# A change to a kernel

A Trainium2 kernel in Tile for eight cores. Each change is traced through the code before it is run; then its result is given, and at the end why.

## The inputs

From the reference program:

~~~python
D_MODEL = 1024
BATCH = 1
SEQ = 1024
DEPTH = 2
H_DN = 4
DK_DN = 128
DV_DN = 128
DN_CONV = 4
DN_CHUNK = 64
H_FOX = 4
D_FOX = 128
D_DIFF = 64
H_DIFF = D_MODEL // (2 * D_DIFF)
ROPE_THETA = 10000.0
Q_BLOCK = 128
D_FF = 128 * ((8 * D_MODEL // 3 + 127) // 128)
FFN_CONV = 3
EPS = 1e-6
N_EVEN = (DEPTH + 1) // 2
N_ODD = DEPTH // 2
DN_QKV = H_DN * (2 * DK_DN + DV_DN)
EV_SIZES = (DN_QKV, H_DN * DV_DN, H_DN, H_DN, H_FOX * D_FOX, H_FOX * D_FOX, H_FOX * D_FOX, H_FOX)
EV_IN = DN_QKV + H_DN * DV_DN + 2 * H_DN + 3 * H_FOX * D_FOX + H_FOX
OD_IN = 3 * D_MODEL
kernel_name = 'hybrid_deltanet_fox_diffattn_convffn'
_drawn_inputs = setup_float32
def setup_float32(seed: int = 0) -> dict:
    key = jax.random.key(0)
    ks = jax.random.split(key, 20)
    f32 = jnp.float32
    nrm = lambda kk, shape, scale: jax.random.normal(kk, shape, f32) * scale
    dt = jnp.exp(jax.random.uniform(ks[5], (N_EVEN, H_DN), f32, math.log(1e-3), math.log(1e-1)))
    return {
        'x': nrm(ks[0], (BATCH, SEQ, D_MODEL), 1.0),
        'ev_norm_w': 1.0 + nrm(ks[1], (N_EVEN, D_MODEL), 0.02),
        'ev_w_in': nrm(ks[2], (N_EVEN, D_MODEL, EV_IN), D_MODEL ** -0.5),
        'dn_conv_w': nrm(ks[3], (N_EVEN, DN_CONV, DN_QKV), DN_CONV ** -0.5),
        'dn_a_log': jnp.log(jax.random.uniform(ks[4], (N_EVEN, H_DN), f32, 1.0, 16.0)),
        'dn_dt_bias': dt + jnp.log(-jnp.expm1(-dt)),
        'dn_norm_w': 1.0 + nrm(ks[6], (N_EVEN, DV_DN), 0.02),
        'fox_f_bias': 2.0 + nrm(ks[7], (N_EVEN, H_FOX), 0.5),
        'ev_w_out': nrm(ks[8], (N_EVEN, D_MODEL, D_MODEL), D_MODEL ** -0.5),
        'od_norm_w': 1.0 + nrm(ks[9], (N_ODD, D_MODEL), 0.02),
        'od_w_in': nrm(ks[10], (N_ODD, D_MODEL, OD_IN), D_MODEL ** -0.5),
        'diff_lambda': nrm(ks[11], (N_ODD, 4, D_DIFF), 0.1),
        'diff_subln_w': 1.0 + nrm(ks[12], (N_ODD, 2 * D_DIFF), 0.02),
        'od_w_out': nrm(ks[13], (N_ODD, D_MODEL, D_MODEL), D_MODEL ** -0.5),
        'ffn_norm_w': 1.0 + nrm(ks[14], (DEPTH, D_MODEL), 0.02),
        'ffn_w_up': nrm(ks[15], (DEPTH, D_MODEL, 2 * D_FF), D_MODEL ** -0.5),
        'ffn_conv_w': nrm(ks[16], (DEPTH, FFN_CONV, D_FF), FFN_CONV ** -0.5),
        'ffn_conv_b': nrm(ks[17], (DEPTH, D_FF), 0.02),
        'ffn_w_down': nrm(ks[18], (DEPTH, D_FF, D_MODEL), D_FF ** -0.5),
        'final_norm_w': 1.0 + nrm(ks[19], (D_MODEL,), 0.02),
    }
def setup_float32(seed=0):
    import zlib
    import numpy as np
    out = dict(_drawn_inputs(seed))
    spreads = {}
    factors = {'dn_norm_w': 5.028,
     'od_norm_w': 3.233,
     'diff_subln_w': 6.279,
     'ffn_norm_w': 2.696,
     'ffn_conv_b': 4.001,
     'final_norm_w': 2.837}
    for name, (base, spread) in spreads.items():
        noise = np.random.default_rng([zlib.crc32(name.encode()), seed]).standard_normal(out[name].shape)
        drawn = base * np.exp(spread * noise) if base else spread * noise
        out[name] = __import__('jax').numpy.asarray(drawn.astype(out[name].dtype))
    for name, factor in factors.items():
        out[name] = (out[name] * factor).astype(out[name].dtype)
    return out
def setup_inputs():
    return {k: jnp.asarray(v).astype(jnp.bfloat16) for k, v in setup_float32(0).items()}
~~~

## The kernel

This version passes the check below. Parts that the changes do not touch are left out, as marked.

~~~python
import math
import numpy as np
from concourse import bass, mybir
BF = mybir.dt.bfloat16
F16 = mybir.dt.float16
F32 = mybir.dt.float32
ALU = mybir.AluOpType
AF = mybir.ActivationFunctionType
AX = mybir.AxisListType.X
RG = [list(range(8))]
D = 1024
FF = 2816
FC = FF // 8
EPS = 1e-6
# ... lines 15 to 22 left out
def _constants():
    i = np.arange(128)
    ident = np.eye(128, dtype=np.float32)
    ones = np.ones((128, 128), np.float32)
    rot = np.zeros((128, 128), np.float32)
# ... lines 28 to 33 left out
    for l in range(7):
        jj, ii = i[:, None] >> l, i[None, :] >> l
        lev.append(((ii & 1) == 1) & (jj == ii - 1))
    c16 = np.concatenate([ident, ones, rot] + [m.astype(np.float32) for m in lev], axis=1)
    c32 = np.concatenate([ident, (i[:, None] <= i[None, :]).astype(np.float32), ones], axis=1)
# ... lines 39 to 45 stand in the diff
    return (
        c16.astype(np.float16),
        c32.astype(np.float32),
        _bf16(cbf),
        cs.astype(np.float16),
    )
class _Gate:
    def __init__(self, tc):
        self.tc = tc
    def __call__(self, dma, behind, order_only=False):
        self.tc.add_manual_dep(
            dma.ins,
            behind.ins.name,
# ... lines 59 to 64 left out
def kernel(tc, ins, outs):
    nc = tc.nc
    out = outs[0]
    V, S, G, T, SY = nc.vector, nc.scalar, nc.gpsimd, nc.tensor, nc.sync
    pid = nc.partition_id()
    head = pid // 2
# ... lines 71 to 74 left out
    cbf_d = nc.inline_tensor(cbf_np, name="cbf_const")
    cs_d = nc.inline_tensor(cs_np, name="cs_const")
    gate = _Gate(tc)
    from contextlib import ExitStack
    with ExitStack() as st:
        P = st.enter_context(tc.sbuf_pool(name="persist", bufs=1))
        W = st.enter_context(tc.sbuf_pool(name="work", bufs=2))
        st0 = ExitStack()
        L0 = st0.enter_context(tc.sbuf_pool(name="layer0", bufs=1))
        stA = ExitStack()
        PSA = stA.enter_context(tc.psum_pool(name="psuma", bufs=1))
        def psa(name="a", dt=F32, shape=(128, 512)):
            return PSA.tile(list(shape), dt, name=name, tag="a", bufs=4)
        def dump(ap):
            n = ap.free_size()
            dt_ = P.tile([128, n], BF, name="dbgt")
            V.tensor_copy(out=dt_[:], in_=ap)
            SY.dma_start(out=out[0].rearrange("(p a) d -> p (a d)", p=128)[:, 0:n], in_=dt_[:])
        epsd = P.tile([128, 1], F32, name="epsd")
        V.memset(epsd[:], EPS)
        warm_t = P.tile([128, 1], F32, name="warm_t")
        def act_table(func, after):
            n = after.shape[0]
            S.activation(out=warm_t[0:n, :], in_=after, func=func, scale=0.0, bias=epsd[0:n, :])
# ... lines 99 to 116 stand in the diff
            hn = W.tile([128, D], F16, name="hnrow", tag="hnrow", bufs=1)
            hT = W.tile([128, 8, 128], F16, name="hT" + name, tag="hT", bufs=1)
            V.tensor_scalar(out=hn[:, 0:512], in0=xap[:, 0:512], scalar1=r, scalar2=None, op0=ALU.mult)
            S.activation(out=hn[:, 512:1024], in_=xap[:, 512:1024], func=AF.Copy, scale=r)
            for g in range(2):
                p = ps("tp", F16, (128, 4, 128))
                for k in range(4):
                    T.transpose(p[:, k, :], hn[:, 512 * g + 128 * k : 512 * g + 128 * k + 128], ident)
                scale_t(hT, p, widx, 4 * g, 4)
            warm(ps("warm")[:, 0:512], 9, hn[:, 512:1024])
# ... lines 127 to 134 left out
        def out_proj(steps, wt, pc, widx=None, ps=None, pieces=None):
            count = {c: sum(len(g) for c_, g in steps if c_ == c) for c in range(2)}
            done = {0: 0, 1: 0}
            if widx is None:
                for c, grp in steps:
                    half_mm(c, grp, wt, pc, count, done)
                    if done[c] == count[c]:
                        sl = slice(512 * c, 512 * c + 512)
                        V.tensor_tensor(out=x32[:, sl], in0=pc[c], in1=x32[:, sl], op=ALU.add)
                return None
            hn = hn_tiles(pieces)
# ... lines 146 to 148 left out
            ss = W.tile([128, 4], F32, name="ss", tag="ss")
            junk = W.tile([128, 512], F16, name="junk", tag="junk", bufs=1)
            block = ExitStack()
            cc = block.enter_context(
                tc.collective(replica_groups=RG, shared_outs=[*hn, rr[:]], sems=len(hn) + 1)
            )
            for c, grp in steps:
                half_mm(c, grp, wt, pc, count, done)
                if done[c] < count[c]:
                    continue
                sl = slice(512 * c, 512 * c + 512)
                V.tensor_tensor(out=x16[:, sl], in0=pc[c], in1=x32[:, sl], op=ALU.add)
                p = ps("tp", F16, (128, 4, 128))
                for k in range(4):
                    T.transpose(p[:, k, :], x16[:, 512 * c + 128 * k : 512 * c + 128 * k + 128], ident)
                k0 = 0
                for g, n in enumerate(pieces):
                    if k0 // 4 == c:
                        scale_t(hT, p[:, k0 % 4 : k0 % 4 + n, :], widx, k0, n)
                        bcast(cc, g, hT[:, k0 : k0 + n, :], hn[g], repeat="R p k f -> S p R k f")
# ... lines 169 to 181 stand in the diff
                p = ps("rb", F32, (128, 128))
                rb = T.matmul(p[:], lhsT=ss[:, 3:4].to_broadcast([128, 128]), rhs=id32, start=True, stop=True)
                gate(rb, behind, order_only=True)
                V.tensor_copy(out=rs[:, 0:128], in_=p[:])
                bcast(cc, len(hn), rs[:], rr[:], repeat="R p f -> S p R f")
                block.close()
            return hn, rr, send_rstd
        def half_mm(c, grp, wt, pc, count, done):
            for l_, r_ in grp:
                T.matmul(pc[c], lhsT=l_, rhs=wt(r_, c), start=(done[c] == 0), stop=(done[c] == count[c] - 1))
# ... lines 192 to 195 left out
        def hn_tiles(pieces):
            hn = [W.tile([128, 8, 2, 128], F16, name=f"hn{g}", tag=f"hn{g}", bufs=1)[:] for g in range(2)]
            if len(pieces) == 3:
                return hn + [W.tile([128, 8, 4, 128], F16, name="hn2", tag="hn2", bufs=1)[:]]
# ... lines 200 to 206 left out
        def proj(outs_, hn, wfn, ks=range(8)):
            last = None
            for k in ks:
                for c, ap in outs_:
                    last = T.matmul(
                        ap, lhsT=wfn(k), rhs=at_k(hn, k)[:, 4 * c : 4 * c + 4, :], start=(k == 0), stop=(k == 7)
                    )
            return last
# ... lines 215 to 218 left out
        SY.dma_start(out=xb, in_=ins["x"][0])
        c16 = P.tile([128, 1280], F16, name="c16")
        SY.dma_start(out=c16[:, 0:128], in_=c16_d[:, 0:128])
        ident, ones16, rotm = c16[:, 0:128], c16[:, 128:256], c16[:, 256:384]
        lev = [c16[:, 384 + 128 * l : 512 + 128 * l] for l in range(7)]
        nw = P.tile([128, 4, 8], BF, name="nw")
        SY.dma_start(out=nw[:, 0, :], in_=ins["ev_norm_w"][0].rearrange("(k p) -> p k", p=128))
        evw = ins["ev_w_in"][0].rearrange("(k p) c -> p k c", p=128)
        w12 = L0.tile([128, 8, 12], BF, name="w12")
        SY.dma_start(out=w12[:, :, 0:8], in_=evw[:, :, 2048:2056])
        SY.dma_start(out=w12[:, :, 8:12], in_=evw[:, :, 3592:3596])
        brow = L0.tile([128, 12], BF, name="brow")
        V.memset(brow[:], 0.0)
        SY.dma_start(out=brow[:, 4:8], in_=ins["dn_dt_bias"][0].partition_broadcast(128))
        SY.dma_start(out=brow[:, 8:12], in_=ins["fox_f_bias"][0].partition_broadcast(128))
        wqkv = L0.tile([128, 8, 3, 128], BF, name="wqkv")
        def load_qkv(a):
            return SY.dma_start(
# ... lines 237 to 250 stand in the diff
        gall = L0.tile([128, 8, 12], F32, name="gall")
        with tc.collective(replica_groups=RG, shared_outs=[*hn, gall[:]], sems=5) as cc:
            gather_hn(cc, hT0, hn)
            pg = psa("pg", F32, (128, 12))
            for k in range(8):
                T.matmul(pg[:], lhsT=hT0[:, k, :], rhs=w12[:, k, :], start=(k == 0), stop=(k == 7))
            gt = L0.tile([128, 3, 12], F32, name="gt")
            V.tensor_tensor(out=gt[:, 0, :], in0=pg[:], in1=brow[:], op=ALU.add)
            V.tensor_scalar(out=gt[:, 0, 0:4], in0=gt[:, 0, 0:4], scalar1=-1.0, scalar2=None, op0=ALU.mult)
            V.tensor_scalar(out=gt[:, 0, 8:12], in0=gt[:, 0, 8:12], scalar1=-1.0, scalar2=None, op0=ALU.mult)
            S.activation(out=gt[:, 1, :], in_=gt[:, 0, :], func=AF.Softplus)
            gs_i = V.tensor_scalar(out=gt[:, 2, :], in0=gt[:, 1, :], scalar1=-1.0, scalar2=None, op0=ALU.mult)
            bcast(cc, 4, gt[:, 2, :], gall[:], repeat="R p c -> S p R c")
# ... lines 264 to 280 stand in the diff
        ld(out=dnw[:], in_=ins["dn_norm_w"][0].partition_broadcast(128))
        for a, nm_ in ((1, "ffn_norm_w"), (2, "od_norm_w"), (3, "ffn_norm_w")):
            ld(out=nw[:, a, :], in_=ins[nm_][a // 3 if a != 2 else 0].rearrange("(k p) -> p k", p=128))
        def load_wout(src, behind):
            t = P.tile([128, 8, D], BF, name="wout", tag="wout")
            s = src.rearrange("(k p) n -> p k n", p=128)
            for g in range(2):
                gate(SY.dma_start(out=t[:, 4 * g : 4 * g + 4, :], in_=s[:, 4 * g : 4 * g + 4, :]), behind)
            return t
        def load_wup(i, behind):
            t = P.tile([128, 8, 2, FC], BF, name="wup", tag="wup")
            src = ins["ffn_w_up"][i].rearrange("(k p) c -> p k c", p=128)
            for g in range(2):
                gate(SY.dma_start(out=t[:, :, g, :], in_=src[:, :, bass.ds(pid * FC + g * FF, FC)]), behind)
            return t
        def load_ffn_small(i, behind):
            cw = W.tile([128, 3, 4], BF, name="fcw", tag="fcw")
            src = ins["ffn_conv_w"][i].rearrange("t c -> c t")
# ... lines 299 to 304 left out
        def load_wdown(i, behind):
            t = P.tile([128, 8, 3, D], BF, name="wdown", tag="wdown")
            src = ins["ffn_w_down"][i].rearrange("(r q) n -> q r n", r=8)
# ... lines 308 to 329 left out
        def proj_v(dst, hn, wfn, ps, rr=None):
# ... lines 331 to 357 left out
        def deltanet():
            with ExitStack() as sa:
                A = sa.enter_context(tc.sbuf_pool(name="dn", bufs=1))
                PS0 = sa.enter_context(tc.psum_pool(name="psumd", bufs=1))
                def psc(name="c", dt=F32, shape=(128, 512)):
                    return PS0.tile(list(shape), dt, name=name, tag="c", bufs=2)
                def pse(name="e", dt=F32, shape=(128, 512)):
                    return PS0.tile(list(shape), dt, name=name, tag="e", bufs=3)
                def psf(name="f", dt=F32, shape=(128, 512)):
                    return PS0.tile(list(shape), dt, name=name, tag="f", bufs=3)
                gbeta = gate_col(A, 0)
                gdt = gate_col(A, 1)
# ... lines 370 to 487 stand in the diff
                    for g in range(2):
                        bs = slice(4 * g, 4 * g + 4)
                        if l == 0:
                            p0 = psc("pz0", F16, (128, 4, 128))
                            for b in range(4):
                                T.transpose(p0[:, b, :], ATls[:, 4 * g + b, :], ident)
                            V.tensor_tensor(out=X[:, bs, :], in0=idb, in1=p0[:], op=ALU.subtract)
                            V.tensor_tensor(out=XT[:, bs, :], in0=idb, in1=ATls[:, bs, :], op=ALU.subtract)
                            continue
                        def ev(t, odd):
                            return t[:, bs, :].rearrange("p b (n two s) -> p (b n) two s", two=2, s=s)[:, :, odd, :]
# ... lines 499 to 518 left out
                        for b in range(4):
                            T.matmul(
                                px[:, 1, 64 * b : 64 * b + 64],
                                lhsT=Zp[:, 4 * g + b, :],
                                rhs=ev1(XT, b, 1),
                                start=True,
                                stop=True,
                            )
                        if l < 6:
                            S.activation(out=ev(X, 0), in_=px[:, 0, :].rearrange("p (bn s) -> p bn s", s=s), func=AF.Copy)
# ... lines 529 to 550 stand in the diff
                    p = pse("tpk", F16, (128, 4, 128))
                    for b in range(4):
                        T.transpose(p[:, b, :], kT[:, 512 * g + 128 * b : 512 * g + 128 * b + 128], ident)
                    pv = pse("tpv", F16, (128, 4, 128))
                    for b in range(4):
                        T.transpose(
                            pv[:, b, :], vT[:, 512 * g + 128 * b : 512 * g + 128 * b + 128], ident
                        )
                    V.tensor_tensor(
                        out=Kbg[:, bs, 0:128], in0=p[:], in1=ecol[:, 0, bs].unsqueeze(2).to_broadcast([128, 4, 128]), op=ALU.mult
                    )
                    V.tensor_tensor(
                        out=KDQ[:, bs, 0:128], in0=p[:], in1=ecol[:, 1, bs].unsqueeze(2).to_broadcast([128, 4, 128]), op=ALU.mult
                    )
                    V.tensor_tensor(
                        out=Kbg[:, bs, 128:256], in0=pv[:], in1=ecol[:, 3, bs].unsqueeze(2).to_broadcast([128, 4, 128]), op=ALU.mult
# ... lines 567 to 591 stand in the diff
                qk_part(1)
                WU = A.tile([128, 8, 256], F16, name="WU")
                MT = A.tile([128, 8, 128], F16, name="MT")
                PT = A.tile([128, 8, 128], F16, name="PT")
                for g in range(4):
                    p = psc("pwu", F32, (128, 2, 256))
                    for b in range(2):
# ... lines 599 to 607 stand in the diff
                    S.activation(out=MT[:, bs, :], in_=p2[:, :, 0:128], func=AF.Copy, scale=-1.0)
                    V.tensor_tensor(out=PT[:, bs, :], in0=QgT[:, bs, :], in1=p2[:, :, 128:256], op=ALU.subtract)
                z_gate(A, psf)
                S16 = A.tile([128, 8, 128], F16, name="S16")
                S32 = A.tile([128, 2, 128], F32, name="S32")
                sq = A.tile([128, 128], F16, name="osq", tag="osq", bufs=2)
                so = A.tile([128, 3, 8], F32, name="so")
                po = [pse("po", F32, (128, 4, 128)) for _ in range(2)]
                for b in range(8):
                    o_ = po[b // 4][:, b % 4, :]
                    if b < 7:
                        p = psc("pst", F32, (128, 128))
                        T.matmul(p[:], lhsT=KDQ[:, b, 0:128], rhs=WU[:, b, 128:256], start=True, stop=(b == 0))
                        if b > 0:
                            T.matmul(p[:], lhsT=MT[:, b, :], rhs=S16[:, b, :], start=False, stop=True)
                            V.scalar_tensor_tensor(
                                out=S16[:, b + 1, :], in0=S32[:, b % 2, :], scalar=ecol[:, 2, b : b + 1], in1=p[:], op0=ALU.mult, op1=ALU.add
                            )
                            V.scalar_tensor_tensor(
                                out=S32[:, (b + 1) % 2, :], in0=S32[:, b % 2, :], scalar=ecol[:, 2, b : b + 1], in1=p[:], op0=ALU.mult, op1=ALU.add
                            )
                        else:
                            V.tensor_copy(out=S16[:, 1, :], in_=p[:])
                            S.activation(out=S32[:, 1, :], in_=p[:], func=AF.Copy)
# ... lines 632 to 640 stand in the diff
                        out=osend[:, bs, :], in0=po[g][:], in1=so[:, 2, bs].unsqueeze(2).to_broadcast([128, 4, 128]), op=ALU.mult
                    )
        def fox():
            with ExitStack() as sa:
                A = sa.enter_context(tc.sbuf_pool(name="fox", bufs=1))
                PS0 = sa.enter_context(tc.psum_pool(name="psumx", bufs=1))
                def psf(name="f", dt=F32, shape=(128, 512)):
                    return PS0.tile(list(shape), dt, name=name, tag="f", bufs=4)
                def pst0(name="t", dt=F32, shape=(128, 512)):
                    return PS0.tile(list(shape), dt, name=name, tag="t", bufs=2)
                def pso(name="o", dt=F32, shape=(128, 128)):
                    return PS0.tile(list(shape), dt, name=name, tag="o", bufs=2)
# ... lines 653 to 689 left out
                for i in range(7, -1, -1):
# ... lines 691 to 694 left out
                    for ch in range(nch):
# ... lines 696 to 701 left out
                        V.tensor_tensor_reduce(
# ... lines 703 to 705 left out
                            scale=1.0,
# ... lines 707 to 709 left out
                            accum_out=mx[:, i, ch : ch + 1],
# ... lines 711 to 745 left out
        V.tensor_tensor(out=og[:], in0=zs[:], in1=oh[:, :, 0, :], op=ALU.mult)
# ... lines 747 to 750 left out
        V.tensor_copy(out=ogT[:], in_=p[:])
# ... lines 752 to 760 left out
        def ffn(i, wup, cw, wdown, hnrr, on_gather=None, widx=None):
# ... lines 762 to 766 left out
            hn, rr, send_rstd = hnrr
# ... lines 768 to 770 left out
            gact = []
# ... lines 772 to 787 left out
            with tc.collective(replica_groups=RG, shared_outs=[h[:] for h in hr], sems=3) as cc:
                for t in range(3):
# ... lines 790 to 800 left out
                    S.activation(
                        out=a2[0:m, :], in_=gp[0:m, 2 : 2 + D], func=AF.Identity, scale=cf[0:m, t, 2:3], bias=cf[0:m, t, 3:4]
                    )
                    t1 = FP.tile([128, D], F16, name="t1", tag="t1")
                    t0 = FP.tile([128, D], F16, name="t0", tag="t0")
                    S.activation(out=t1[0:m, :], in_=gp[0:m, 1 : 1 + D], func=AF.Copy, scale=cf[0:m, t, 1:2])
                    V.tensor_scalar(out=t0[0:m, :], in0=gp[0:m, 0:D], scalar1=cf[0:m, t, 0:1], scalar2=None, op0=ALU.mult)
                    V.tensor_tensor(out=t1[0:m, :], in0=t1[0:m, :], in1=a2[0:m, :], op=ALU.add)
                    V.tensor_tensor(out=t1[0:m, :], in0=t1[0:m, :], in1=t0[0:m, :], op=ALU.add)
                    ga = FP.tile([128, D], F16, name=f"ga{t}", tag=f"ga{t}", bufs=1)
                    S.activation(out=ga[0:m, :], in_=t1[0:m, :], func=AF.Silu)
                    for c in range(2):
# ... lines 813 to 819 stand in the diff
                    if t == 2:
                        V.memset(hm[96:128, :, :], 0.0)
                    for c in range(2):
                        p = pst("pval") if t == 0 else pss("pval")
                        proj(
                            [(c, p[0:m, :])],
                            hn,
                            lambda k, t=t: wup[:, k, 1, 128 * t : 128 * t + tm[t]],
                        )
                        V.tensor_tensor(
                            out=hm[0:m, 4 * c : 4 * c + 4, :].rearrange("p a b -> p (a b)"),
                            in0=p[0:m, :],
                            in1=gact[t][0:m, 512 * c : 512 * c + 512],
# ... lines 833 to 836 left out
            res = out_proj(
# ... lines 838 to 841 left out
                ps=pss,
# ... lines 843 to 869 left out
        hn, rr, send_rstd = hnrr
# ... lines 871 to 886 left out
        for a in (1, 0):
# ... lines 888 to 890 left out
            for c in range(2):
                sl = slice(512 * c, 512 * c + 512)
# ... lines 893 to 906 left out
        gate(V.tensor_tensor(out=prd[:], in0=lv[:, :, 0, :], in1=lv[:, :, 1, :], op=ALU.mult), roped)
        lam = L1.tile([128, 4], F32, name="lam")
        V.tensor_reduce(out=lam[:, 0:2], in_=prd[:], axis=AX, op=ALU.add)
        S.activation(out=lam[:, 0:2], in_=lam[:, 0:2], func=AF.Exp)
        V.tensor_tensor(out=lam[:, 2:3], in0=lam[:, 1:2], in1=lam[:, 0:1], op=ALU.subtract)
        V.tensor_scalar(out=lam[:, 2:3], in0=lam[:, 2:3], scalar1=-LAMBDA_INIT, scalar2=None, op0=ALU.add)
        subf = L1.tile([128, 1], F32, name="subf")
        gate(V.tensor_scalar(out=subf[:], in0=subw[:, 0:1], scalar1=1.0 - LAMBDA_INIT, scalar2=None, op0=ALU.mult), roped)
# ... lines 915 to 917 left out
        V.tensor_copy(out=rcol[:], in_=rr[:, :, 128])
# ... lines 919 to 926 left out
        dn2 = L1.tile([128, 8, 2, 2], F32, name="dn2")
# ... lines 928 to 930 left out
        sso = L1.tile([128, 3, 8], F32, name="sso")
        for i in range(7, -1, -1):
# ... lines 933 to 935 left out
            E = L1.tile([128, 2, D], F16, name="E", tag="E", bufs=2)
            for m in range(2):
# ... lines 938 to 961 left out
                for ch, p in enumerate(pp):
                    S.activation(
                        out=E[:, m, n * ch : n * ch + n],
                        in_=p[:, 0:n],
                        func=AF.Exp,
                        scale=0.125,
# ... lines 968 to 975 stand in the diff
            V.tensor_scalar(
                out=rat[:, i : i + 1],
                in0=dn2[:, i, 0, 0:1],
                scalar1=rd2[:, i, 1:2],
# ... lines 980 to 983 left out
            V.tensor_scalar(out=E[:, 1, 0:N], in0=E[:, 1, 0:N], scalar1=rat[:, i : i + 1], scalar2=None, op0=ALU.mult)
            V.tensor_tensor(out=E[:, 0, 0:N], in0=E[:, 0, 0:N], in1=E[:, 1, 0:N], op=ALU.add)
            pt = pst("ptp", F16, (128, 8, 128))
            for j in range(i + 1):
                T.transpose(pt[:, j, :], E[:, 0, 128 * j : 128 * j + 128], ident)
            PdT = L1.tile([128, 8, 128], F16, name="PdT", tag="PdT", bufs=2)
            if i % 2:
                S.activation(out=PdT[:, 0 : i + 1, :], in_=pt[:, 0 : i + 1, :], func=AF.Copy)
            else:
                V.tensor_copy(out=PdT[:, 0 : i + 1, :], in_=pt[:, 0 : i + 1, :])
            po2 = pst("po2", F32, (128, 128))
            for j in range(i + 1):
                T.matmul(po2[:], lhsT=PdT[:, j, :], rhs=v2[:, j, :], start=(j == 0), stop=(j == i))
# ... lines 997 to 1004 stand in the diff
            bs = slice(4 * g, 4 * g + 4)
            V.tensor_tensor(
                out=on[:, bs, :], in0=oall[:, bs, :], in1=sso[:, 2, bs].unsqueeze(2).to_broadcast([128, 4, 128]), op=ALU.mult
            )
            p = pst("pon", F16, (128, 4, 128))
            for b in range(4):
                T.transpose(p[:, b, :], on[:, 4 * g + b, :], ident)
            if g == 0:
                V.tensor_scalar(out=onT[:, bs, :], in0=p[:], scalar1=subf[:], scalar2=None, op0=ALU.mult)
            else:
                S.activation(out=onT[:, bs, :], in_=p[:], func=AF.Copy, scale=subf[:])
# ... lines 1016 to 1021 left out
        hnrr = out_proj(
# ... lines 1023 to 1026 left out
            ps=pst,
# ... lines 1028 to 1039 left out
        with tc.collective(replica_groups=RG, shared_outs=ygs, sems=4) as cc:
            for g in range(4):
                sl = slice(256 * g, 256 * g + 256)
# ... lines 1043 to 1048 left out
~~~

## The check

Each version is built for the chip and then run in the instruction-level simulator with its race detector on. The run must end, and the outputs must be finite and agree with the reference within bounds. A version can fail by a data race, a semaphore race, a deadlock, NaN or inf, wrong values, a read of memory that it has not written, or a refusal by the build. The simulator fills memory that was never written with NaN and refuses most reads of bytes that still belong to an earlier tile. Tile gives a tile its slot at its first write; tiles of one tag take their slots in the order in which the code first writes them, while other ready work may be reordered; a deadlock over slots is found when the kernel is built. The race detector takes semaphore waits and drains, with what follows from them, as order. Queue order serves between TensorE's matmuls and transposes, except in the row-tile case below; on another engine it does not order a compute instruction's write after an earlier compute instruction's read, whatever the distance. It also counts as data races, when nothing orders them, two engines on one PSUM bank and 32-partition quadrant, reads included; two matmuls from different row tiles of one tiling mode into one bank and quadrant; and two Pool instructions in which different Q7 cores both read or both write the same 16 partitions, the cores being counted from each operand's start partition. A wait on an engine's compute instruction covers its earlier compute instructions. Most reads of SBUF or PSUM bytes last written under another tensor's name are refused, padding included.

## Change 1, to the kernel above

~~~diff
--- before.py
+++ after.py
@@ -39,7 +39,7 @@
     k, q = i[:, None], i[None, :]
     neg_incl = np.where(k <= q, 0.0, NEG)
     neg_strict = np.where(k < q, 0.0, NEG)
-    cbf = np.concatenate([ident, neg_incl, neg_strict, neg_incl.T, ones], axis=1)
+    cbf = np.concatenate([ident, neg_incl, neg_strict, neg_incl.T, ones, -ident], axis=1)
     inv = 1.0 / (10000.0 ** (np.arange(32, dtype=np.float32) * 2.0 / 64)).astype(np.float32)
     ang = inv[:, None].astype(np.float32) * np.arange(1024, dtype=np.float32)[None, :]
     cs = np.concatenate([np.tile(np.cos(ang), (4, 1)), np.tile(np.sin(ang), (4, 1))], axis=1)
@@ -99,18 +99,19 @@
         def bcast(cc, k, sendt, recvt, **kw):
             cc.remote_dma_broadcast_einops(recvt, sendt, remote_sem=cc.sems[k], **kw)
             cc.wait_inc(cc.sems[k], 16, acquire=[recvt])
+        def inv_sqrt(dst, src):
+            return G.tensor_scalar(out=dst, in0=src, scalar1=EPS, scalar2=-0.5, op0=ALU.add, op1=ALU.pow)
         def rstd_of(parts, n):
             ss = W.tile([128, 4], F32, name="ss", tag="ss")
             junk = W.tile([128, 512], F16, name="junk", tag="junk", bufs=1)
             for a, ap in enumerate(parts):
                 m = ap.free_size()
                 S.activation(
-                    out=junk[:, 0:m], in_=ap, func=AF.Square, scale=1.0 / 16.0, accum_out=ss[:, a : a + 1]
+                    out=junk[:, 0:m], in_=ap, func=AF.Square, scale=n**-0.5, accum_out=ss[:, a : a + 1]
                 )
             if len(parts) == 2:
                 V.tensor_tensor(out=ss[:, 0:1], in0=ss[:, 0:1], in1=ss[:, 1:2], op=ALU.add)
-            S.activation(out=ss[:, 2:3], in_=ss[:, 0:1], func=AF.Sqrt, scale=256.0 / n, bias=epsd[:])
-            V.reciprocal(out=ss[:, 3:4], in_=ss[:, 2:3])
+            inv_sqrt(ss[:, 3:4], ss[:, 0:1])
             return ss[:, 3:4]
         def norm_t(xap, widx, name, ps):
             r = rstd_of([xap[:, 0:512], xap[:, 512:1024]], D)
@@ -169,13 +170,12 @@
                     k0 += n
                 V.tensor_tensor(out=x32[:, sl], in0=pc[c], in1=x32[:, sl], op=ALU.add)
                 S.activation(
-                    out=junk[:], in_=x32[:, sl], func=AF.Square, scale=1.0 / 16.0, accum_out=ss[:, c : c + 1]
+                    out=junk[:], in_=x32[:, sl], func=AF.Square, scale=D**-0.5, accum_out=ss[:, c : c + 1]
                 )
             def send_rstd(ps, func, behind):
                 rs = W.tile([128, 132], F16, name="rs", tag="rs", bufs=1)
                 V.tensor_tensor(out=ss[:, 0:1], in0=ss[:, 0:1], in1=ss[:, 1:2], op=ALU.add)
-                S.activation(out=ss[:, 2:3], in_=ss[:, 0:1], func=AF.Sqrt, scale=256.0 / D, bias=epsd[:])
-                V.reciprocal(out=ss[:, 3:4], in_=ss[:, 2:3])
+                inv_sqrt(ss[:, 3:4], ss[:, 0:1])
                 act_table(func, ss[:, 3:4])
                 V.memset(rs[:, 128:132], 0.0)
                 V.tensor_copy(out=rs[:, 128:129], in_=ss[:, 3:4])
@@ -237,14 +237,16 @@
                 out=wqkv[:, :, a, :], in_=evw[:, :, bass.ds(head * 128 + half * 2056 + 512 * a, 128)]
             )
         load_qkv(1)
-        cbf = P.tile([128, 640], BF, name="cbf")
-        idbf, neg_incl, neg_strict, neg_qk, onesbf = (cbf[:, 128 * a : 128 * a + 128] for a in range(5))
+        cbf = P.tile([128, 768], BF, name="cbf")
+        idbf, neg_incl, neg_strict, neg_qk, onesbf, negid = (cbf[:, 128 * a : 128 * a + 128] for a in range(6))
         SY.dma_start(out=cbf[:, 0:128], in_=cbf_d[:, 0:128])
         cwt = L0.tile([128, 3, 4], BF, name="cwt")
         V.memset(cwt[:], 0.0)
         dcw = ins["dn_conv_w"][0].rearrange("t c -> c t")
-        SY.dma_start(out=cwt[:, 1, :], in_=dcw[bass.ds(head * 128 + 512, 128), :])
-        act_table(AF.Sqrt, epsd[:])
+        for a in (1, 0, 2):
+            SY.dma_start(out=cwt[:, a, :], in_=dcw[bass.ds(head * 128 + 512 * a, 128), :])
+        alog = L0.tile([128, 4], BF, name="alog")
+        SY.dma_start(out=alog[:], in_=ins["dn_a_log"][0].partition_broadcast(128))
         x32 = P.tile([128, D], F32, name="x32")
         hT0 = norm_t(xb, 0, "0", psa)
         hn = hn_tiles((2, 2, 2, 2))
@@ -264,17 +266,13 @@
         V.tensor_copy(out=x32[:], in_=xb)
         def ld(**kw):
             return gate(SY.dma_start(**kw), gs_i)
-        gate(load_qkv(0), gs_i)
         c32 = P.tile([128, 384], F32, name="c32")
         ld(out=c32[:], in_=c32_d[:, :])
         id32, ucum, ones32 = c32[:, 0:128], c32[:, 128:256], c32[:, 256:384]
         ld(out=c16[:, 128:1280], in_=c16_d[:, 128:1280])
-        ld(out=cbf[:, 128:640], in_=cbf_d[:, 128:640])
-        alog = L0.tile([128, 4], BF, name="alog")
-        ld(out=alog[:], in_=ins["dn_a_log"][0].partition_broadcast(128))
+        ld(out=cbf[:, 128:768], in_=cbf_d[:, 128:768])
+        gate(load_qkv(0), gs_i)
         gate(load_qkv(2), gs_i)
-        for a in (0, 2):
-            ld(out=cwt[:, a, :], in_=dcw[bass.ds(head * 128 + 512 * a, 128), :])
         wz = L0.tile([128, 8, 512], BF, name="wz")
         ld(out=wz[:], in_=evw[:, :, 1536:2048])
         dnw = L0.tile([128, 128], BF, name="dnw")
@@ -370,118 +368,128 @@
                 pk_ = [psf(f"pdn{c}") for c in range(2)]
                 proj([(0, pk_[0][:]), (1, pk_[1][:])], hn, lambda k: wqkv[:, k, 1, :])
                 cwf = A.tile([128, 3, 4], F32, name="cwf")
+                V.tensor_copy(out=cwf[:], in_=cwt[:])
                 dg = A.tile([128, 3, 4, 128], BF, name="dg", tag="dg")
-                def silu_half(dst, p, shape):
-                    th = A.tile([128, 512], F32, name="th", tag="E", bufs=2)
-                    m = shape[0]
-                    S.activation(out=th[0:m, :], in_=p, func=AF.Tanh)
-                    return V.scalar_tensor_tensor(out=dst, in0=th[0:m, :], scalar=1.0, in1=p, op0=ALU.add, op1=ALU.mult)
-                def conv_silu(a, m, p):
-                    V.tensor_copy(out=cwf[:, a, :], in_=cwt[:, a, :])
+                def diag(a):
                     for t in range(4):
                         V.tensor_scalar(
                             out=dg[:, a, t, :], in0=idbf, scalar1=cwf[:, a, t : t + 1], scalar2=0.5, op0=ALU.mult, op1=ALU.mult
                         )
+                def silu_half(dst, p):
+                    th = A.tile([128, 512], F32, name="th", tag="th", bufs=2)
+                    S.activation(out=th[:], in_=p, func=AF.Tanh)
+                    return V.scalar_tensor_tensor(out=dst, in0=th[:], scalar=1.0, in1=p, op0=ALU.add, op1=ALU.mult)
+                def conv_silu(a, p, norm):
                     pad = A.tile([128, 3 + D], F16, name=f"pad{a}", tag="pad", bufs=2)
                     V.memset(pad[:, 0:3], 0.0)
                     sil = A.tile([128, D], F16, name=f"sil{a}")
                     for c in range(2):
-                        if c == 0:
-                            S.activation(out=pad[0:m, 3 + 512 * c : 515 + 512 * c], in_=p[c][0:m, :], func=AF.Copy)
-                        else:
-                            V.tensor_copy(out=pad[0:m, 3 + 512 * c : 515 + 512 * c], in_=p[c][0:m, :])
+                        sl = slice(512 * c, 512 * c + 512)
+                        S.activation(out=pad[:, 3 + 512 * c : 515 + 512 * c], in_=p[c][:], func=AF.Copy)
                         pc = psf("pconv")
                         for t in range(4):
                             T.matmul(
-                                pc[0:m, :],
-                                lhsT=dg[0:m, a, t, 0:m],
-                                rhs=pad[0:m, 512 * c + t : 512 * c + t + 512],
+                                pc[:],
+                                lhsT=dg[:, a, t, :],
+                                rhs=pad[:, 512 * c + t : 512 * c + t + 512],
                                 start=(t == 0),
                                 stop=(t == 3),
                             )
-                        silu_half(sil[0:m, 512 * c : 512 * c + 512], pc[0:m, :], (m, 512))
+                        silu_half(sil[:, sl], pc[:])
+                        if norm is not None:
+                            sq = A.tile([128, 512], BF, name="sq", tag="sq", bufs=2)
+                            V.tensor_tensor(out=sq[:], in0=sil[:, sl], in1=sil[:, sl], op=ALU.mult)
+                            pn = pse("pn", F32, (128, 4))
+                            for b in range(4):
+                                T.matmul(
+                                    pn[:, b : b + 1],
+                                    lhsT=sq[:, 128 * b : 128 * b + 128],
+                                    rhs=onesbf[:, 0:1],
+                                    start=True,
+                                    stop=True,
+                                )
+                            V.tensor_scalar(
+                                out=norm[:, 0, 4 * c : 4 * c + 4], in0=pn[:], scalar1=EPS, scalar2=None, op0=ALU.add
+                            )
+                            V.reciprocal(out=norm[:, 1, 4 * c : 4 * c + 4], in_=norm[:, 0, 4 * c : 4 * c + 4])
                     return sil
                 act_table(AF.Tanh, kcol)
-                kT = conv_silu(1, 128, pk_)
-                lnr = A.tile([128, 2, 8], F32, name="lnr")
-                def ln_norm(a, src, ps):
-                    psq = ps("psq", F32, (128, 8))
-                    sq = A.tile([128, D], F16, name="sq", tag="pad", bufs=2)
-                    for c in range(2):
-                        sl = slice(512 * c, 512 * c + 512)
-                        V.tensor_tensor(out=sq[:, sl], in0=src[:, sl], in1=src[:, sl], op=ALU.mult)
-                    for b in range(8):
-                        T.matmul(
-                            psq[:, b : b + 1], lhsT=sq[:, 128 * b : 128 * b + 128], rhs=ones16[:, 0:1], start=True, stop=True
-                        )
-                    i_ = S.activation(out=lnr[:, a, :], in_=psq[:], func=AF.Ln, bias=epsd[:])
-                    V.tensor_scalar(out=lnr[:, a, :], in0=lnr[:, a, :], scalar1=-0.5, scalar2=None, op0=ALU.mult)
-                    return i_
-                act_table(AF.Ln, kT[:, 1023:1024])
-                lnk = ln_norm(0, kT, psc)
+                diag(1)
                 ea = A.tile([128, 4], F32, name="ea")
-                gate(S.activation(out=ea[:], in_=alog[:], func=AF.Exp), lnk)
+                S.activation(out=ea[:], in_=alog[:], func=AF.Exp)
                 pcs = pse("pcs", F32, (128, 2, 8))
                 V.tensor_scalar(
                     out=gdt[:], in0=gdt[:], scalar1=ea[:, bass.ds(head, 1)], scalar2=-500.0, op0=ALU.mult, op1=ALU.max
                 )
                 T.matmul(pcs[:, 0, :], lhsT=ucum, rhs=gdt[:], start=True, stop=True)
                 T.matmul(pcs[:, 1, :], lhsT=ones32, rhs=gdt[:], start=True, stop=True)
-                col = A.tile([128, 8, 8], F32, name="col")
+                col = A.tile([128, 5, 8], F32, name="col")
                 V.tensor_copy(out=col[:, 0:2, :], in_=pcs[:, 0:2, :])
                 V.tensor_tensor(out=col[:, 3, :], in0=col[:, 0, :], in1=gbeta[:], op=ALU.add)
-                V.tensor_tensor(out=col[:, 3, :], in0=col[:, 3, :], in1=lnr[:, 0, :], op=ALU.add)
-                V.tensor_tensor(out=col[:, 5, :], in0=lnr[:, 0, :], in1=col[:, 0, :], op=ALU.subtract)
-                V.tensor_tensor(out=col[:, 7, :], in0=col[:, 1, :], in1=col[:, 5, :], op=ALU.add)
-                ecol = A.tile([128, 4, 8], F32, name="ecol")
-                def row_bcast(p, src, g, mask=None):
+                hl = A.tile([128, 3, 2, 8], F16, name="hl")
+                def split(a, src):
+                    V.tensor_copy(out=hl[:, a, 0, :], in_=col[:, src, :])
+                    V.tensor_tensor(out=hl[:, a, 1, :], in0=col[:, src, :], in1=hl[:, a, 0, :], op=ALU.subtract)
+                split(0, 0)
+                split(1, 3)
+                V.tensor_scalar(out=col[:, 4, :], in0=col[:, 0, :], scalar1=-0.5 * math.log(128.0), scalar2=None, op0=ALU.add)
+                split(2, 4)
+                V.tensor_tensor(out=col[:, 2, :], in0=col[:, 1, :], in1=col[:, 0, :], op=ALU.subtract)
+                def decay(dst, a, g, mask=None):
+                    p = pse("prow", F32, (128, 4, 128))
                     for b in range(4):
-                        for a in range(2):
+                        bb = 4 * g + b
+                        for h in range(2):
                             T.matmul(
                                 p[:, b, :],
-                                lhsT=hl[:, src - 3, a, 4 * g + b : 4 * g + b + 1].to_broadcast([128, 128]),
+                                lhsT=hl[:, a, h, bb : bb + 1].to_broadcast([128, 128]),
                                 rhs=ident,
-                                start=(a == 0),
-                                stop=(a == 1 and mask is None),
+                                start=(h == 0),
+                                stop=(h == 1 and mask is None),
                             )
                         if mask is not None:
+                            for h in range(2):
+                                T.matmul(
+                                    p[:, b, :], lhsT=negid, rhs=hl[:, 0, h, bb : bb + 1].to_broadcast([128, 128]), start=False, stop=False
+                                )
                             T.matmul(p[:, b, :], lhsT=idbf, rhs=mask, start=False, stop=True)
-                hl = A.tile([128, 2, 2, 8], F16, name="hl")
-                def split(src):
-                    V.tensor_copy(out=hl[:, src - 3, 0, :], in_=col[:, src, :])
-                    V.tensor_tensor(out=hl[:, src - 3, 1, :], in0=col[:, src, :], in1=hl[:, src - 3, 0, :], op=ALU.subtract)
-                split(3)
-                def exp_bias(p, dst, g):
-                    for b in range(4):
-                        S.activation(
-                            out=dst[:, b, :], in_=p[:, b, :], func=AF.Exp, bias=col[:, 5, 4 * g + b : 4 * g + b + 1]
-                        )
+                    S.activation(out=dst, in_=p[:], func=AF.Exp)
                 AT = A.tile([128, 8, 128], F16, name="AT")
                 Kbg = A.tile([128, 8, 256], F16, name="Kbg")
                 KDQ = A.tile([128, 8, 256], F16, name="KDQ")
+                Zps = {}
+                def fill_zp(l):
+                    Zps[l] = A.tile([128, 8, 128], F16, name=f"Zp{l}", tag="Zp", bufs=4)
+                    G.tensor_copy(out=Zps[l][:], in_=ident.unsqueeze(1).to_broadcast([128, 8, 128]))
+                for l in range(1, 5):
+                    fill_zp(l)
+                E1 = [A.tile([128, 4, 128], F16, name=f"E1{g}") for g in range(2)]
+                for g in range(2):
+                    decay(E1[g][:], 1, g, neg_strict)
+                nk = A.tile([128, 4, 8], F32, name="nk")
+                nq = A.tile([128, 2, 8], F32, name="nq")
+                kT = conv_silu(1, pk_, nk)
                 for g in range(2):
                     bs = slice(4 * g, 4 * g + 4)
-                    p = pse("prow", F32, (128, 4, 128))
-                    row_bcast(p, 3, g, neg_strict)
-                    E1 = A.tile([128, 4, 128], F32, name="E1", tag="E", bufs=2)
-                    exp_bias(p, E1, g)
                     pk = psc("pkk", F32, (128, 4, 128))
                     for b in range(4):
                         kb = kT[:, 512 * g + 128 * b : 512 * g + 128 * b + 128]
                         T.matmul(pk[:, b, :], lhsT=kb, rhs=kb, start=True, stop=True)
-                    V.tensor_tensor(out=AT[:, bs, :], in0=pk[:], in1=E1[:], op=ALU.mult)
+                    for b in range(4):
+                        bb = 4 * g + b
+                        V.scalar_tensor_tensor(
+                            out=AT[:, bb, :], in0=pk[:, b, :], scalar=nk[:, 1, bb : bb + 1], in1=E1[g][:, b, :], op0=ALU.mult, op1=ALU.mult
+                        )
                 idb = ident.unsqueeze(1).to_broadcast([128, 4, 128])
                 X = A.tile([128, 8, 128], F16, name="X")
                 XT = A.tile([128, 8, 128], F16, name="XT")
                 def level(l):
                     s = 1 << l
-                    ATls = A.tile([128, 8, 128], F16, name="ATl", tag="ATl", bufs=2)
-                    if l:
-                        Zp = A.tile([128, 8, 128], F16, name="Zp", tag="Zp", bufs=3)
-                        G.tensor_copy(out=Zp[:], in_=ident.unsqueeze(1).to_broadcast([128, 8, 128]))
+                    ATls = A.tile([128, 8, 128], F16, name="ATl", tag="ATl", bufs=4)
+                    Zp = Zps.get(l)
                     for g in range(2):
                         bs = slice(4 * g, 4 * g + 4)
-                        eng = V if l < 4 else G
+                        eng = V if l < 3 else G
                         eng.tensor_tensor(
                             out=ATls[:, bs, :], in0=AT[:, bs, :], in1=lev[l].unsqueeze(1).to_broadcast([128, 4, 128]), op=ALU.mult
                         )
@@ -529,22 +537,32 @@
                         S.activation(out=ev(XT, 1), in_=px[:, 1, :].rearrange("p (bn s) -> p bn s", s=s), func=AF.Copy)
                 for l in range(7):
                     level(l)
-                p = [psf(f"pdn{c}") for c in range(2)]
-                for c in range(2):
-                    proj([(c, p[c][:])], hn, lambda k: wqkv[:, k, 0, :])
-                qT = conv_silu(0, 128, p)
-                p = [psf(f"pdn{c}") for c in range(2)]
-                for c in range(2):
-                    proj([(c, p[c][:])], hn, lambda k: wqkv[:, k, 2, :])
-                vT = conv_silu(2, 128, p)
-                lnq = ln_norm(1, qT, pse)
-                V.scalar_tensor_tensor(
-                    out=col[:, 4, :], in0=col[:, 0, :], scalar=-0.5 * math.log(128.0), in1=lnr[:, 1, :], op0=ALU.add, op1=ALU.add
-                )
-                S.activation(out=ecol[:, 0, :], in_=col[:, 3, :], func=AF.Exp)
-                S.activation(out=ecol[:, 1, :], in_=col[:, 7, :], func=AF.Exp)
-                S.activation(out=ecol[:, 2, :], in_=col[:, 1, :], func=AF.Exp)
-                gate(S.activation(out=ecol[:, 3, :], in_=gbeta[:], func=AF.Exp), lnk)
+                    if l in (1, 2):
+                        fill_zp(l + 4)
+                ecol = A.tile([128, 4, 8], F32, name="ecol")
+                for a, src in enumerate((col[:, 3, :], col[:, 2, :], col[:, 1, :], gbeta[:])):
+                    S.activation(out=ecol[:, a, :], in_=src, func=AF.Exp)
+                eqs = [A.tile([128, 4, 128], F16, name=f"eq{g}") for g in range(2)]
+                E2 = [A.tile([128, 4, 128], F16, name=f"E2{g}") for g in range(2)]
+                for a, e_ in ((2, -0.5), (3, 0.5)):
+                    G.tensor_scalar(out=nk[:, a, :], in0=nk[:, 0, :], scalar1=e_, scalar2=None, op0=ALU.pow)
+                V.tensor_tensor(out=ecol[:, 1, :], in0=ecol[:, 1, :], in1=nk[:, 2, :], op=ALU.mult)
+                V.tensor_tensor(out=ecol[:, 3, :], in0=ecol[:, 3, :], in1=nk[:, 3, :], op=ALU.mult)
+                for g in range(2):
+                    decay(eqs[g][:], 2, g)
+                    decay(E2[g][:], 2, g, neg_incl)
+                    G.tensor_tensor(
+                        out=E2[g][:], in0=E2[g][:], in1=nk[:, 2, 4 * g : 4 * g + 4].unsqueeze(2).to_broadcast([128, 4, 128]), op=ALU.mult
+                    )
+                for a in (0, 2):
+                    diag(a)
+                    p = [psf(f"pdn{c}") for c in range(2)]
+                    for c in range(2):
+                        proj([(c, p[c][:])], hn, lambda k: wqkv[:, k, a, :])
+                    if a == 0:
+                        qT = conv_silu(0, p, nq)
+                    else:
+                        vT = conv_silu(2, p, None)
                 QgT = A.tile([128, 8, 128], F16, name="QgT")
                 def token_major(g):
                     bs = slice(4 * g, 4 * g + 4)
@@ -567,25 +585,17 @@
                     )
                 def qk_part(g):
                     bs = slice(4 * g, 4 * g + 4)
-                    p = pse("prow", F32, (128, 4, 128))
-                    row_bcast(p, 4, g)
-                    eq = A.tile([128, 4, 128], F16, name="eq", tag="eq", bufs=1)
-                    E2 = A.tile([128, 4, 128], F32, name="E2", tag="E", bufs=2)
-                    S.activation(out=eq[:], in_=p[:], func=AF.Exp)
-                    V.tensor_tensor(out=E2[:], in0=p[:], in1=neg_incl.unsqueeze(1).to_broadcast([128, 4, 128]), op=ALU.add)
-                    exp_bias(E2, E2, g)
                     V.tensor_tensor(
                         out=QgT[:, bs, :],
                         in0=qT[:, 512 * g : 512 * g + 512].rearrange("p (b c) -> p b c", b=4),
-                        in1=eq[:],
+                        in1=eqs[g][:],
                         op=ALU.mult,
                     )
                     pq = pse("pqk", F32, (128, 4, 128))
                     for b in range(4):
                         sl = slice(512 * g + 128 * b, 512 * g + 128 * b + 128)
                         T.matmul(pq[:, b, :], lhsT=kT[:, sl], rhs=qT[:, sl], start=True, stop=True)
-                    V.tensor_tensor(out=KDQ[:, bs, 128:256], in0=pq[:], in1=E2[:], op=ALU.mult)
-                split(4)
+                    V.tensor_tensor(out=KDQ[:, bs, 128:256], in0=pq[:], in1=E2[g][:], op=ALU.mult)
                 token_major(0)
                 token_major(1)
                 qk_part(0)
@@ -599,9 +609,14 @@
                         T.matmul(p[:, b, 0:256], lhsT=XT[:, 2 * g + b, :], rhs=Kbg[:, 2 * g + b, :], start=True, stop=True)
                     bs = slice(2 * g, 2 * g + 2)
                     if g % 2:
-                        V.tensor_copy(out=WU[:, bs, :], in_=p[:, :, 0:256])
+                        V.tensor_tensor(
+                            out=WU[:, bs, :], in0=p[:], in1=nk[:, 2, bs].unsqueeze(2).to_broadcast([128, 2, 256]), op=ALU.mult
+                        )
                     else:
-                        S.activation(out=WU[:, bs, :], in_=p[:, :, 0:256], func=AF.Copy)
+                        for b in range(2):
+                            S.activation(
+                                out=WU[:, 2 * g + b, :], in_=p[:, b, :], func=AF.Copy, scale=nk[:, 2, 2 * g + b : 2 * g + b + 1]
+                            )
                     p2 = pse("pmp", F32, (128, 2, 256))
                     for b in range(2):
                         T.matmul(p2[:, b, :], lhsT=WU[:, 2 * g + b, 0:128], rhs=KDQ[:, 2 * g + b, :], start=True, stop=True)
@@ -632,9 +647,9 @@
                     if b > 0:
                         T.matmul(o_, lhsT=PT[:, b, :], rhs=S16[:, b, :], start=True, stop=False)
                     T.matmul(o_, lhsT=KDQ[:, b, 128:256], rhs=WU[:, b, 128:256], start=(b == 0), stop=True)
-                    S.activation(out=sq[:], in_=o_, func=AF.Square, accum_out=so[:, 0, b : b + 1])
-                S.activation(out=so[:, 1, :], in_=so[:, 0, :], func=AF.Sqrt, scale=1.0 / 128, bias=epsd[:])
-                V.reciprocal(out=so[:, 2, :], in_=so[:, 1, :])
+                    S.activation(out=sq[:], in_=o_, func=AF.Square, scale=128.0**-0.5, accum_out=so[:, 0, b : b + 1])
+                V.scalar_tensor_tensor(out=so[:, 1, :], in0=nq[:, 0, :], scalar=EPS, in1=so[:, 0, :], op0=ALU.mult, op1=ALU.add)
+                G.tensor_scalar(out=so[:, 2, :], in0=so[:, 1, :], scalar1=-0.5, scalar2=None, op0=ALU.pow)
                 for g in range(2):
                     bs = slice(4 * g, 4 * g + 4)
                     V.tensor_tensor(
@@ -813,7 +828,6 @@
                         g4 = ga[0:m, 512 * c : 512 * c + 512].rearrange("p (b f) -> p b f", b=4)
                         V.tensor_tensor(out=g4, in0=g4, in1=rrow[c][0:m], op=ALU.mult)
                     gact.append(ga)
-                act_table(AF.Sqrt, gact[2][0:96, 0:1])
                 for t in range(3):
                     m = tm[t]
                     hm = FP.tile([128, 8, 128], F16, name="hm", tag="hm")
@@ -968,8 +982,6 @@
                         bias=nm2[:, i, m : m + 1],
                         accum_out=dn2[:, i, m, ch : ch + 1],
                     )
-            if i == 0:
-                act_table(AF.Sqrt, dn2[:, 0, 1, 0:1])
             if nch == 2:
                 V.tensor_tensor(out=dn2[:, i, :, 0], in0=dn2[:, i, :, 0], in1=dn2[:, i, :, 1], op=ALU.add)
             V.reciprocal(out=rd2[:, i, :], in_=dn2[:, i, :, 0])
@@ -997,8 +1009,8 @@
             osq = L1.tile([128, 128], F16, name="osq", tag="osq", bufs=2)
             S.activation(out=osq[:], in_=po2[:], func=AF.Square, scale=rd2[:, i, 0:1], accum_out=sso[:, 0, i : i + 1])
             V.tensor_scalar(out=oall[:, i, :], in0=po2[:], scalar1=rd2[:, i, 0:1], scalar2=None, op0=ALU.mult)
-        S.activation(out=sso[:, 1, :], in_=sso[:, 0, :], func=AF.Sqrt, scale=1.0 / 128, bias=epsd[:])
-        V.reciprocal(out=sso[:, 2, :], in_=sso[:, 1, :])
+        V.tensor_scalar(out=sso[:, 1, :], in0=sso[:, 0, :], scalar1=1.0 / 128, scalar2=None, op0=ALU.mult)
+        inv_sqrt(sso[:, 2, :], sso[:, 1, :])
         on = L1.tile([128, 8, 128], F16, name="on")
         onT = L1.tile([128, 8, 128], F16, name="onT")
         for g in range(2):
~~~

### Trace

1. Hunks in order.
 - Constants: cbf grows from 5 to 6 blocks of 128 by `-ident`.
 - Norms: `inv_sqrt` on Pool replaces Sqrt plus reciprocal in `rstd_of` and `send_rstd`. The Square scale becomes n**-0.5, and `ss[:, 2:3]` falls out of use.
 - Loads: cbf is 768 wide; all three cwt slices and alog load early; `load_qkv(0)` moves later.
 - deltanet: new conv/norm, `decay` through PE, tiles E1, E2, eqs, nk, nq, th, sq; Zp bufs 3 to 4, ATl 2 to 4; Ln removed.
 - Tail: WU scaled by `nk[:, 2]`, and `so` from nq.
 - FFN and layer 1: two Sqrt preloads dropped; `sso` goes through `inv_sqrt`.

2. cbf. Are all 768 columns written before use? `cbf[:, 0:128]` loads early and `ld(out=cbf[:, 128:768]...)` fills the rest. Blocks: ident 0, neg_incl 128, neg_strict 256, transpose 384, ones 512, -ident 640. `range(6)` unpacks six names in that order. `onesbf[:, 0:1]` is column 512 and `negid` is 640:768, both inside the second DMA.

3. Norm arithmetic. Before: sqrt(sum(x²)/256 · 256/n + EPS), then reciprocal. Now accumulation is sum(x²)/n, and Pool gives (s+EPS)^-0.5. For two parts, both scaled by 1/32, the sum is mean(x²). Same value. Operands are SBUF fp32 `[128,1]`, so the Trainium skill's ban on GpSimd in PSUM (the PSUM page) is not touched. `act_table(func, ss[:, 3:4])` and the copy into rs read column 3, written by Pool. Column 2 has no printed reader left. Does Pool's `ALU.pow` exist? The skill does not say; it remains a small risk of refusal.

4. Early loads. `cwt` is memset, then slices 1, 0, 2 arrive on it; `V.tensor_copy(out=cwf[:], in_=cwt[:])` reads all three, and Tile carries the dependency. `alog` is now allocated before its only printed reader `ea`. The moved gates were order edges, not data edges.

5. `decay`, run for g=0, b=0 with mask. PE writes p[:,0,:]: h=0 start=True, h=1 stop=False, two `negid` matmuls with start=False, then the mask with stop=True. Group b=1 then starts with start=True, which clears bits over the whole bank. Could that spoil b=0? Group 0 is already complete, only bits are cleared, and nothing adds to it again. b=3 behaves alike. Without mask: h=1 stops. The p tile is 4·128·4 = 2048 bytes, one bank.
 Values: lhsT broadcast with ident gives row q: hl[q]; negid with a broadcast rhs gives -col0[k] on partition k. So E1 = exp(col3[q] - col0[k] + mask), fp32 in PSUM. hl rows 0, 1, 2 hold col 0, 3, 4: `split(0,0)`, `split(1,3)`, `split(2,4)`, each written before its decay. col rows 0 to 4 are all written. Masked entries add NEG last, as the old bias form did in sum; NEG's line is left out, but the exponent equals the old one apart from the norm logs.
 bf16 lhsT with f16 rhs: the gate matmul already pairs hT0 f16 with w12 bf16.

6. Does moving the key norm out keep the algebra? Let n be the key norm squared plus EPS. Old AT carried n_k^-½ n_q^-½; the new one carries n_k^-1 by `scalar=nk[:, 1, bb : bb + 1]` on partition k. That is A' = N^½ A N^-½, so the inverse is T' = N^½ T N^-½. The true W is T N^-½ Kβe^g = N^-½ T' (Kβe^g): Kbg's K uses ecol0 = exp(col3) without norm, and WU is multiplied by nk[2] = n^-½. It matches. U = N^-½ T' N^½ βV: ecol3 is multiplied by nk[3] = n^½. It matches.
 KDQ key part: ecol1 = exp(col1-col0)·n^-½. It matches. KDQ query part: E2[k,q] times nk[2] on partition k, and pq[k,q]. It matches.

7. Query norm. Old QgT and E2 had the n_q factor; both now lack it, so o' = o·√n_q. The accumulator holds mean(o'²). `so[:,1]` = nq0·EPS + mean(o'²) = n_q(mean(o²)+EPS). The power -0.5 times o' gives o/√(mean(o²)+EPS). nq[:,0] has token on partition and block 4c+b, the same index as `so[:, 0, b]`. All eight columns are written by c=0 and c=1. The new f16 tiles E1, E2 and eqs hold bounded decays; no overflow is seen.

8. `pn`: lhsT sq[:,128b:128b+128], rhs ones column, out `[128 tokens,1]`. Each is start/stop in one matmul, so bank clearing costs nothing. bf16 squares round independently over 128 terms, and the sum is fp32.

9. PSUM slots. psf bufs=3: the two pdn tiles take two, pconv c=0 the third, pconv c=1 needs pk_[0], whose last reader is the pad copy of c=0, already earlier. For a=0, the new pdn pair waits on pconv readers (Tanh and V), which do not wait on it. Same for a=2. pse bufs=3: pcs, prow, prow, pn, pn and so on, each with its reader directly after it, except tpk, which is read after tpv is written, and the two po tiles, which are held together: two slots of the three; E2 and eqs outlive prow in SBUF. No cycle arises.

10. Zp ring of 4. `fill_zp` 1..4 first-write four slots; after level 1, `fill_zp(5)` wants Zp1's slot, whose readers are all in level 1, already issued. After level 2, Zp6 takes Zp2's. Levels 5 and 6 find `Zps.get(l)` set; level 0 gives None but `continue`s before Zp appears. The order of first writes is the order of the code, so the slot wait closes. ATl with 4 slots only loosens.

11. Pool neighbours. E2's G multiply reads nk[2], written by a Pool instruction. The skill's GPSIMD page warns that Pool instructions are not a barrier between cores; here every operand starts at partition 0, core k reads what core k wrote, and Tile adds the semaphore wait for the dependency. `G.tensor_tensor` for ATls at l=3 reads AT (V) and lev, with start partition 0. E2 in place reads ACT's output behind a wait.

12. WU. Odd g: in0 p `[128,2,256]` in PSUM, in1 SBUF broadcast `[128,2,256]`: one PSUM input, legal on V. Even g: two activations with pointer scale nk, fp32 SBUF. All of WU is written.

13. Names. lnr, lnk, row_bcast, exp_bias have no remaining printed use; `lambda k: wqkv[:, k, a, :]` is called inside its own iteration, so a is 0 then 2. Conv's local sq is apart from the later `osq` tile. `diag(0)` and `diag(2)` precede their convs.

14. Space. The A pool grows: E1 2048, eqs +1024, E2 2048, sq 2048, Zp 2048, ATl 4096, and cbf +256: about 13.5 KB per partition. Pools in left-out lines prevent a total, so a refusal for space cannot be excluded.

15. Weighing. No certain fault was met. The remaining possible ones are space and Pool's pow at the build, then precision from the similarity-scaled f16 inverse. The riskiest new access is `Zps[5]` into Zp1's slot, closed by `if l in (1, 2): fill_zp(l + 4)` standing after `level(l)`. The forecast is that the version will pass.

Verdict before the run: it passes the check (chance of passing: 77 in 100).

### Result

The version was refused by the build.

~~~text
AssertionError: tensor_scalar on nc.gpsimd: op0=add and op1=pow must each be one of bypass, add, subtract, mult, max, min, is_equal, is_gt, is_ge, is_le, is_lt, the Pool engine's TENSOR_SCALAR op set (neuron-cc: NCC_IXCG966 "Instruction engine check failed (Pool)"; a bit-vector op pair is a Vector-engine-only form there, NCC_IBIR766). not_equal and the bit-vector ops run on nc.vector.tensor_scalar; divide, pow, mod and abs_max on neither engine's tensor_scalar
~~~

## Trying a fix

Steps 3 and 15 named it as a risk: Pool's `ALU.pow`. `inv_sqrt` passes op0=add, op1=pow to `G.tensor_scalar`; the message excludes pow on Pool and Vector. The `nk` and `so` lines repeat the slip. A repair can supply these square roots and inverses elsewhere: ScalarE Sqrt, then `V.reciprocal`.

~~~diff
--- before.py
+++ after.py
@@ -101,5 +101,6 @@
             cc.wait_inc(cc.sems[k], 16, acquire=[recvt])
         def inv_sqrt(dst, src):
-            return G.tensor_scalar(out=dst, in0=src, scalar1=EPS, scalar2=-0.5, op0=ALU.add, op1=ALU.pow)
+            S.activation(out=src, in_=src, func=AF.Sqrt, bias=epsd[:])
+            return V.reciprocal(out=dst, in_=src)
         def rstd_of(parts, n):
             ss = W.tile([128, 4], F32, name="ss", tag="ss")
@@ -545,6 +546,6 @@
                 eqs = [A.tile([128, 4, 128], F16, name=f"eq{g}") for g in range(2)]
                 E2 = [A.tile([128, 4, 128], F16, name=f"E2{g}") for g in range(2)]
-                for a, e_ in ((2, -0.5), (3, 0.5)):
-                    G.tensor_scalar(out=nk[:, a, :], in0=nk[:, 0, :], scalar1=e_, scalar2=None, op0=ALU.pow)
+                S.activation(out=nk[:, 3, :], in_=nk[:, 0, :], func=AF.Sqrt)
+                V.reciprocal(out=nk[:, 2, :], in_=nk[:, 3, :])
                 V.tensor_tensor(out=ecol[:, 1, :], in0=ecol[:, 1, :], in1=nk[:, 2, :], op=ALU.mult)
                 V.tensor_tensor(out=ecol[:, 3, :], in0=ecol[:, 3, :], in1=nk[:, 3, :], op=ALU.mult)
@@ -650,5 +651,6 @@
                     S.activation(out=sq[:], in_=o_, func=AF.Square, scale=128.0**-0.5, accum_out=so[:, 0, b : b + 1])
                 V.scalar_tensor_tensor(out=so[:, 1, :], in0=nq[:, 0, :], scalar=EPS, in1=so[:, 0, :], op0=ALU.mult, op1=ALU.add)
-                G.tensor_scalar(out=so[:, 2, :], in0=so[:, 1, :], scalar1=-0.5, scalar2=None, op0=ALU.pow)
+                S.activation(out=so[:, 1, :], in_=so[:, 1, :], func=AF.Sqrt)
+                V.reciprocal(out=so[:, 2, :], in_=so[:, 1, :])
                 for g in range(2):
                     bs = slice(4 * g, 4 * g + 4)
~~~

All three printed pow lines go. The sums already carry their 1/n, so Sqrt needs only `epsd` as bias; `nk` and `so` already contain EPS. Sqrt overwrites `ss[:, 0:1]`, `sso[:, 1, :]` and `so[:, 1, :]`, which have no later printed reader. No tile is added. The refusal came at the build, so a space total, the mixed-dtype Pool multiply of `E2` or the precision of the unnormalised inverse may still show. Passing remains more likely. Chance of passing: 73 in 100.

The patched version passed the check.

The run confirms that the repair cures the fault; it was not run on a chip. No run tested the three sites apart. The cause says the message "excludes pow on Pool and Vector", but it excludes pow only in their `tensor_scalar`. "No later printed reader" holds only of the values that Sqrt overwrites: `V.reciprocal` reads each root from the same bytes. The patch gives up roots off ScalarE; the new convolution, `decay` and dropped Sqrt preloads stay.

## Why change 1 failed

The deciding rule comes from the message: on Pool, both ops of a `tensor_scalar` must belong to a listed set, whatever the operands' shape or memory. `add` belongs to it, but one unlisted op is enough for the refusal. Moving the line to the Vector engine would not have made it legal. Before the change these lines were protected by another form: a ScalarE `AF.Sqrt` activation followed by `V.reciprocal`, or Ln and Exp for the key norm.

On a chip. The build refuses this version, so no program exists and nothing reaches a chip.

The trace in hindsight. Step 3 met the place and let it go: it asked "Does Pool's `ALU.pow` exist?" and left "a small risk of refusal". The PSUM test that it made was beside the point. No printed line before the change uses `ALU.pow` or a `G.tensor_scalar`; the printed Pool compute ops are `tensor_copy` and `tensor_tensor`. Three new sites in an untried form deserved the first rank. Step 15 did name pow among the possible faults but ranked it below a pass. The patched version bears out the algebra of steps 3, 6 and 7 within the check's bounds, and the space that step 14 could not total was enough.

One smaller slip. Step 14's listed items do add to 13,568 bytes, about 13.25 KiB, but it counts `cbf` in the A pool, though `cbf = P.tile([128, 768], BF, name="cbf")` puts it in the persistent pool, and it leaves out small new tiles such as `nk` and `nq`. The two 2048-byte slots of tag "th" need no entry, since they replace the two of tag "E".

To carry over. When a change uses an ALU op in an instruction on an engine where the printed kernel does not already use it, check it against the op set of that engine's particular instruction, since `pow` was refused in Pool's `tensor_scalar` although the operands were ordinary SBUF tiles.
